# Transformer block with windowed attention, gated convolution and squared-ReLU feed-forward

A Trainium2 kernel in Tile, and a series of changes to it. Each change is traced through the code, then its result is given.

The kernel runs RMS normalisation, windowed attention, a gated convolution branch, their projections and a squared-ReLU feed-forward layer over a 1024 by 1024 activation. `split` cuts an FP32 operand into a high and a low F32R part, and the projection and feed-forward matmuls sum three partial products in PSUM. `weave` interleaves the attention units of one head pair with the QKV tiles of the next (those of the last pair with gate tiles), while `later` puts off part of each QKV evacuation by a count of steps. The later layers use seven-product block multiplications in `product` and direct ones in `plain`, and they pass intermediates through DRAM tiles. `pin` chains all TensorE instructions in code order, `gate` places an instruction behind the latest matmul or transpose written, and the tags of the pools share rings of slots whose tiles are released after their last reader.

## The inputs

The reference program's inputs, by name, type and shape:

~~~text
x: float32 [1, 1024, 1024]
norm1_g: float32 [1024]
w_in: float32 [1024, 6144]
q_norm_g: float32 [64]
k_norm_g: float32 [64]
rel_bias: float32 [16, 513]
conv_w: float32 [3, 1024]
conv_b: float32 [1024]
w_attn_proj: float32 [1024, 1024]
w_conv_proj: float32 [1024, 1024]
w_gate: float32 [1024, 2048]
b_gate: float32 [2048]
w_out: float32 [1024, 1024]
norm2_g: float32 [1024]
w_up: float32 [1024, 4096]
w_down: float32 [4096, 1024]
~~~

## The kernel

This version passes the check below.

~~~python
from contextlib import ExitStack
import concourse.bass as bass
import concourse.tile as tile
from concourse import mybir
from concourse._compat import with_exitstack
from concourse.masks import make_identity
F32 = mybir.dt.float32
F32R = mybir.dt.float32r
AF = mybir.ActivationFunctionType
ALU = mybir.AluOpType
AX = mybir.AxisListType
PSUM = bass.MemoryType.PSUM
DRAM = bass.MemoryType.DRAM
P = 128
S = 1024
D = 1024
NH = 16
DH = 64
FF = 4096
NT = S // P
ND = D // P
HC = 512
EPS = 1e-6
NEG = -1e30
C_BG = 0
C_CW = 16
C_CB = 40
C_GQ = 48
C_GK = 49
C_G1 = 50
C_G2 = 58
NSV = 66
@with_exitstack
def block_kernel(ctx, tc, x, xt, wqkv, wcnv, wgate, wcp, wap, wout, wup, wdown,
                 biasw, svec, out):
    nc = tc.nc
    const = ctx.enter_context(tc.tile_pool(name="const", bufs=1))
    dram = ctx.enter_context(tc.tile_pool(name="dram", bufs=1, space=DRAM))
    sv = const.tile([P, NSV], F32, name="sv")
    nc.scalar.dma_start(sv[:], svec)
    ident = const.tile([P, P], F32, name="ident")
    make_identity(nc, ident)
    ones = const.tile([P, P], F32, name="ones")
    nc.gpsimd.memset(ones[:], 1.0)
    nhalf = const.tile([P, 8], F32, name="nhalf")
    nc.gpsimd.memset(nhalf[:], -0.5)
    gq8 = const.tile([P, 1], F32, name="gq8")
    nc.vector.tensor_scalar(gq8[:], sv[:, C_GQ:C_GQ + 1], DH ** -0.5, None, op0=ALU.mult)
    last = [None]
    def pin(ins):
        if last[0] is not None:
            tc.add_manual_dep(ins.ins, last[0].ins.name, mybir.DependencyInfo(
                mybir.DependencyClass.NoSync, mybir.DependencyReason.DATA), reason="order")
        last[0] = ins
    def matmul(ps, lhsT, rhs, start, stop, chain=False):
        pin(nc.tensor.matmul(ps, lhsT, rhs, start=start, stop=stop, skip_group_check=chain))
    def transpose(o, i):
        pin(nc.tensor.transpose(o, i, ident[:]))
    def split(hi, lo, src):
        return (nc.scalar.copy(hi, src),
                nc.vector.tensor_tensor(lo, src, hi.bitcast(F32), op=ALU.subtract))
    def gate(ins):
        tc.add_manual_dep(ins.ins, last[0].ins.name, mybir.DependencyInfo(
            mybir.DependencyClass.NoSync, mybir.DependencyReason.DATA), reason="order")
        return ins
    def fetch_w(src, shape, name, pool=None):
        raw = (pool or wp[0]).tile([P] + shape, F32, name=f"r_{name}",
                                   tag="xn" if pool else "raw", bufs=2 if pool else wp[2])
        nc.sync.dma_start(raw[:], src)
        return raw
    def split_w(raw, name, gated=False):
        w = wp[0].tile([P, 2] + list(raw.shape[1:]), F32R, name=f"w_{name}", tag="w", bufs=wp[1])
        ins = split(w[:, 0], w[:, 1], raw[:])
        if gated:
            for i in ins:
                gate(i)
        return w
    def load_w(src, shape, name):
        return split_w(fetch_w(src, shape, name), name)
    def load_t(src, name):
        return [load_w(src[u], [4, P], f"{name}_{u}") for u in range(2)]
    def rstd(y, t, v):
        nc.gpsimd.tensor_tensor(y, v, nhalf[:, :v.shape[1]], op=ALU.pow)
        nc.gpsimd.tensor_tensor(t, y, y, op=ALU.mult)
        nc.gpsimd.tensor_tensor(t, t, v, op=ALU.mult)
    turn = [0]
    def bank(name):
        pool, tag = banks[turn[0] % len(banks)]
        turn[0] += 1
        return pool.tile([P, HC], F32, name=name, tag=tag)
    def t_stages(src, mov, evac, name, order=None):
        st = {}
        def load():
            st["w"] = load_t(src, name)
        def mm(c, kt):
            def go():
                if kt == 0:
                    st[c] = bank(f"ps_{name}_{c}")
                w = st["w"][kt % 2]
                for n, (i, j) in enumerate(((0, 0), (1, 0), (0, 1))):
                    matmul(st[c][:], w[:, i, kt // 2, :], mov[c][:, j, kt, :],
                           kt == 0 and n == 0, kt == ND - 1 and n == 2)
                if kt == ND - 1:
                    evac(c, st[c])
            return go
        return load, [[mm(c, kt) for kt in range(ND)] for c in range(2)]
    hpool = ExitStack()
    apool = hpool.enter_context(tc.tile_pool(name="apool", bufs=2))
    hT = [apool.tile([P, 2, ND, HC], F32R, name=f"hT{c}", tag="act") for c in range(2)]
    rr = const.tile([P, 2, NT], F32, name="rr")
    rb = const.tile([P, S], F32, name="rb")
    const.tile([P, 368], F32, name="pad")
    psm = ExitStack()
    psmm = psm.enter_context(tc.tile_pool(name="psmm", bufs=2, space=PSUM))
    banks = [(psmm, "mm")] * 2
    att = ExitStack()
    aws = ExitStack()
    aw = aws.enter_context(tc.tile_pool(name="aw", bufs=2))
    a1 = att.enter_context(tc.tile_pool(name="a1", bufs=2))
    wp = (aw, 6, 2)
    attp = ExitStack()
    pst = attp.enter_context(tc.tile_pool(name="pst", bufs=3, space=PSUM))
    pss = attp.enter_context(tc.tile_pool(name="pss", bufs=1, space=PSUM))
    psv = attp.enter_context(tc.tile_pool(name="psv", bufs=1, space=PSUM))
    aoD = [dram.tile([P, S], F32, name=f"aoD{p}") for p in range(NH // 2)]
    gD = [dram.tile([P, S], F32, name=f"gD{t}") for t in range(16)]
    mcD = [dram.tile([P, S], F32, name=f"mcD{t}") for t in range(ND)]
    yD = [dram.tile([P, S], F32, name=f"yD{t}") for t in range(ND)]
    mD = [dram.tile([P, S], F32, name=f"mD{t}") for t in range(ND)]
    x2D = [dram.tile([P, S], F32, name=f"x2D{t}") for t in range(ND)]
    h2D = [dram.tile([P, S], F32, name=f"h2D{t}") for t in range(ND)]
    uD = [dram.tile([P, S], F32, name=f"uD{t}") for t in range(FF // P)]
    def row_load(pool, st, parts=1, then=None):
        xg = pool.tile([P, ND, P], F32, name=f"xt{st}", tag="xt", bufs=4)
        n = ND // parts
        for i in range(parts):
            nc.sync.dma_start(xg[:, i * n:(i + 1) * n], xt[st, :, i * n:(i + 1) * n])
            if then:
                then(i)
        return xg
    def row_cut(xg, st, parts=1, gated=False, then=None):
        so = (st % 4) * P
        h = hT[st // 4]
        n = ND // parts
        for i in range(parts):
            k = slice(i * n, (i + 1) * n)
            g = sv[:, C_G1 + i * n:C_G1 + (i + 1) * n].unsqueeze(2).to_broadcast([P, n, P])
            ins = (nc.vector.tensor_tensor(xg[:, k], xg[:, k], g, op=ALU.mult),)
            ins += split(h[:, 0, k, so:so + P], h[:, 1, k, so:so + P], xg[:, k])
            if gated:
                for j in ins:
                    gate(j)
            if then:
                then(i)
    def row_scale(pool, sts):
        n, a = len(sts), sts[0]
        w = pool.tile([P, 4, 4], F32, name=f"rw{a}", tag="rw")
        ss, v, y, t = (w[:, i, :n] for i in range(4))
        for st in sts:
            xn = pool.tile([P, D], F32, name=f"xn{st}", tag="xn")
            nc.sync.dma_start(xn[:], x[st * P:(st + 1) * P, :])
            nc.scalar.activation(xn[:], xn[:], AF.Square, accum_out=w[:, 0, st - a:st - a + 1])
        nc.gpsimd.tensor_scalar(v, ss, 1.0 / D, EPS, op0=ALU.mult, op1=ALU.add)
        nc.gpsimd.tensor_scalar(rr[:, 1, a:a + n], v, EPS, None, op0=ALU.mult)
        rstd(y, t, v)
        nc.gpsimd.tensor_scalar(t, t, -0.5, 1.5, op0=ALU.mult, op1=ALU.add)
        nc.gpsimd.tensor_tensor(rr[:, 0, a:a + n], y, t, op=ALU.mult)
    biast = {}
    def load_bias(p, h):
        if p >= NH // 2:
            return
        bt = biast[p, h] = a1.tile([P, 5 * P], F32, name=f"b{p}_{h}", tag="bias")
        nc.sync.dma_start(bt[:], biasw[2 * p + h])
        nc.gpsimd.memset(bt[0:64, 576:640], NEG)
        nc.gpsimd.memset(bt[64:128, 0:64], NEG)
    PA = [slice(0, DH), slice(DH, P)]
    class Pair:
        pass
    def qkv_stages(p):
        c = Pair()
        c.qq, c.k2, c.qn = [None] * 2, [None] * 2, [None] * 2
        c.raw, c.ws = [None] * 4, [None] * 4
        def fetch(u, pool=None):
            c.raw[u] = fetch_w(wqkv[p, u], [2, 384], f"q{p}_{u}", pool)
        def cut(u, gated=True):
            c.ws[u] = split_w(c.raw[u], f"q{p}_{u}", gated)
        def mm(st, dt):
            hf, s4 = st // 4, st % 4
            def go():
                if st == 0 and dt == 0:
                    c.vt = a1.tile([P, NT, 2, 2, DH], F32R, name=f"vt{p}", tag="vt")
                if s4 == 0 and dt == 0:
                    c.qn[hf] = a1.tile([P, 4, 2, P], F32, name=f"qn{p}_{hf}", tag="qn")
                if dt == 0:
                    c.ps = bank(f"psq{p}_{st}")
                def mms(kt, ps, first, end):
                    for i, j in ps:
                        matmul(c.ps[:, :384], hT[hf][:, i, kt, s4 * P:(s4 + 1) * P],
                               c.ws[kt // 2][:, j, kt % 2, :], first and (i, j) == (0, 0),
                               end and (i, j) == (1, 0))
                if p == 0 and st == 0:
                    mms(dt, ((0, 0), (0, 1)), dt == 0, False)
                    if dt == ND - 1:
                        for kt in range(ND):
                            mms(kt, ((1, 0),), False, kt == ND - 1)
                else:
                    mms(dt, ((0, 0), (0, 1), (1, 0)), dt == 0, dt == ND - 1)
                if dt == ND - 1:
                    evac(st, c.ps)
            return go
        def evac(st, ps):
            hf, s4 = st // 4, st % 4
            qk = ps[:, 0:256].rearrange("p (a b) -> p a b", a=4)
            sq = aw.tile([P, 4, DH], F32, name=f"sq{p}_{st}", tag="sq")
            n = 2 if p == 0 else 1
            b, m = st % n, st - st % n
            if b == 0:
                c.qw = a1.tile([P, 3, 4 * n], F32, name=f"qw{p}_{st}", tag=f"qw{n}")
            w = c.qw
            ss, v, y = (w[:, i, 4 * b:4 * b + 4] for i in range(3))
            nc.scalar.square(sq[:], qk)
            nc.vector.tensor_reduce(ss, sq[:], axis=AX.X, op=ALU.add)
            nc.gpsimd.tensor_scalar(v, ss, 1.0 / DH, rr[:, 1, st:st + 1], op0=ALU.mult, op1=ALU.add)
            if b == n - 1:
                va, ya, ta = (w[:, i, :] for i in (1, 2, 0))
                rstd(ya, ta, va)
                nc.gpsimd.tensor_scalar(ta, ta, -0.5, 1.5, op0=ALU.mult, op1=ALU.add)
                nc.gpsimd.tensor_tensor(ya, ya, ta, op=ALU.mult)
            pv = ps[:, 256:384].rearrange("p (h d) -> p h d", h=2)
            vh, vl = c.vt[:, st, :, 0, :], c.vt[:, st, :, 1, :]
            r = rr[:, 0, st:st + 1]
            def values():
                gate(nc.scalar.activation(vh, pv, AF.Copy, scale=r))
                gate(nc.vector.scalar_tensor_tensor(vl, pv, r, vh.bitcast(F32),
                                                    op0=ALU.mult, op1=ALU.subtract))
            def normed():
                gate(nc.vector.tensor_tensor(
                    c.qn[hf][:, s4].rearrange("p a (h d) -> p (a h) d", h=2),
                    qk, y.unsqueeze(2).to_broadcast([P, 4, DH]), op=ALU.mult))
            later(VN[0], values)
            later(QN[0] + 8 * (n - 1 - b), normed)
        def tr_q(hf):
            def go():
                tq = pst.tile([P, HC], F32, name=f"tq{p}_{hf}", tag="tp")
                for s4 in range(4):
                    transpose(tq[:, s4 * P:(s4 + 1) * P], c.qn[hf][:, s4, 0, :])
                hl = a1.tile([P, 2, HC], F32R, name=f"qh{p}_{hf}", tag="qh", bufs=1)
                nc.scalar.activation(hl[:, 0], tq[:], AF.Copy, scale=gq8[:])
                nc.vector.scalar_tensor_tensor(hl[:, 1], tq[:], gq8[:], hl[:, 0].bitcast(F32),
                                               op0=ALU.mult, op1=ALU.subtract)
                c.qq[hf] = [a1.tile([P, 2, HC], F32R, name=f"q{t}{p}_{hf}", tag=f"q{t}")
                            for t in range(2)]
                for t in range(2):
                    for h in range(2):
                        for o in range(2):
                            nc.sync.dma_start(c.qq[hf][t][PA[o], h, :].bitcast(F32),
                                              hl[PA[h], t].bitcast(F32))
            return go
        def tr_k(hf):
            def go():
                tk = pst.tile([P, HC], F32, name=f"tk{p}_{hf}", tag="tp")
                for s4 in range(4):
                    transpose(tk[:, s4 * P:(s4 + 1) * P], c.qn[hf][:, s4, 1, :])
                kh = a1.tile([P, 2, HC], F32R, name=f"kh{p}_{hf}", tag="kh", bufs=1)
                gk = sv[:, C_GK:C_GK + 1]
                nc.scalar.activation(kh[:, 0], tk[:], AF.Copy, scale=gk)
                nc.vector.scalar_tensor_tensor(kh[:, 1], tk[:], gk, kh[:, 0].bitcast(F32),
                                               op0=ALU.mult, op1=ALU.subtract)
                k2 = c.k2[hf] = a1.tile([P, 2, HC], F32R, name=f"k2{p}_{hf}", tag="k2", bufs=3)
                for h in range(2):
                    for t in range(2):
                        nc.sync.dma_start(k2[PA[t], h, :].bitcast(F32), kh[PA[h], t].bitcast(F32))
            return go
        tiles = [[mm(st, dt) for dt in range(ND)] for st in range(NT)]
        return c, fetch, cut, tiles, [[tr_q(hf), tr_k(hf)] for hf in range(2)]
    def skip():
        pass
    def unit_stages(p, c, m, h):
        lo = slice(h * DH, h * DH + DH)
        pr = {}
        def scores(b):
            i = 2 * m + b
            k0, k1 = P * max(0, i - 4), P * (i + 1)
            w = k1 - k0
            qo = (i % 4) * P
            def go():
                sc = pss.tile([P, 2 * HC], F32, name=f"s{p}_{h}_{i}", tag="s")
                for f in range(2):
                    a, e = max(k0, f * HC), min(k1, (f + 1) * HC)
                    if a < e:
                        o = f * HC
                        for t in range(2):
                            matmul(sc[:, a:e], c.qq[i // 4][t][:, h, qo:qo + P],
                                   c.k2[f][:, h, a - o:e - o], t == 0, t == 1)
                pt = a2.tile([P, 5 * P], F32, name=f"p{p}_{h}_{i}", tag="pr", bufs=4)
                sm = a2.tile([P, 3], F32, name=f"sm{p}_{h}_{i}", tag="sm", bufs=4)
                pw = pt[:, :w]
                nc.vector.tensor_tensor_reduce(pw, sc[:, k0:k1], biast[p, h][:, 5 * P - w:], -1.0,
                                               3e38, ALU.add, ALU.min, sm[:, 0:1])
                nc.scalar.activation(pw, pw, AF.Exp, bias=sm[:, 0:1], scale=-1.0,
                                     accum_out=sm[:, 1:2])
                nc.vector.reciprocal(sm[:, 2:3], sm[:, 1:2])
                nc.vector.tensor_scalar(pw, pw, sm[:, 2:3], None, op0=ALU.mult)
                pr[b] = (pt, k0)
                if i == NT - 1:
                    load_bias(p + 1, h)
            return go
        j0 = max(0, 2 * m - 4)
        items = [(j, (0, 1)) for j in range(max(0, 2 * m - 3), 2 * m + 1)]
        if 2 * m - 4 >= 0:
            items.append((2 * m - 4, (0,)))
        items.append((2 * m + 1, (1,)))
        groups, n = [[]], 0
        for it in items:
            if n + len(it[1]) > 4:
                groups.append([])
                n = 0
            groups[-1].append(it)
            n += len(it[1])
        st = {"n": 0}
        def tr(g):
            def go():
                tp = pst.tile([P, HC], F32, name=f"tp{p}_{h}_{m}_{g}", tag="tp")
                n = 0
                for j, bs in groups[g]:
                    for b in bs:
                        src, k0 = pr[b]
                        transpose(tp[:, n * P:(n + 1) * P], src[:, j * P - k0:(j + 1) * P - k0])
                        n += 1
                pt = st[g] = a2.tile([P, 2, HC], F32R, name=f"pt{p}_{h}_{m}_{g}", tag="pt", bufs=3)
                split(pt[:, 0, :n * P], pt[:, 1, :n * P], tp[:, :n * P])
            return go
        def pv(g):
            def go():
                if g == 0:
                    st["av"] = psv.tile([P, 2 * P], F32, name=f"av{p}_{h}_{m}", tag="av")
                av, n = st["av"], 0
                for j, bs in groups[g]:
                    for t in range(2):
                        matmul(av[:, bs[0] * P:(bs[-1] + 1) * P],
                               c.vt[:, j, h].rearrange("p t d -> p (t d)"),
                               st[g][:, t, n * P:(n + len(bs)) * P],
                               st["n"] == 0, st["n"] == 2 * len(items) - 1)
                        st["n"] += 1
                    n += len(bs)
                if g == len(groups) - 1:
                    if m % 2 == 0 and h == 0:
                        c.ao = a2.tile([P, 4 * P], F32, name=f"ao{p}_{m}", tag="ao")
                    tm = a2.tile([DH, 2 * P], F32, name=f"tm{p}_{h}_{m}", tag="tm", bufs=1)
                    nc.scalar.copy(tm[:], av[DH:P, :])
                    nc.vector.tensor_tensor(c.ao[lo, (m % 2) * 2 * P:(m % 2 + 1) * 2 * P],
                                            av[0:DH, :], tm[:], op=ALU.add)
                    if m % 2 and h:
                        nc.sync.dma_start(aoD[p][:, (m // 2) * HC:(m // 2 + 1) * HC], c.ao[:])
            return go
        k = len(groups)
        ts = [tr(g) for g in range(k)] + [skip] * (3 - k)
        vs = [pv(g) for g in range(k)] + [skip] * (3 - k)
        return [scores(0), scores(1)], ts, vs
    now = [0]
    due = {}
    def later(n, f):
        due.setdefault(now[0] + n, []).append(f)
    def step():
        now[0] += 1
        for f in due.pop(now[0], []):
            f()
    def weave(main, fill):
        done = 0
        for n, f in enumerate(main):
            f()
            upto = len(fill) * (n + 1) // len(main)
            for g in fill[done:upto]:
                g()
            done = upto
            step()
    def plan_weights(fetch, cut):
        for n, u, f in ((18, 0, fetch), (18, 1, fetch), (24, 0, cut), (32, 1, cut),
                        (38, 2, fetch), (38, 3, fetch), (60, 2, cut), (62, 3, cut)):
            later(n, lambda f=f, u=u: f(u))
    QN, VN = [7], [9]
    pairs = [qkv_stages(p) for p in range(NH // 2)]
    cur, fetch, cut, tiles, trs = pairs[0]
    with tc.tile_pool(name="ln1", bufs=2) as ln1:
        xs = {0: row_load(ln1, 0, 2, lambda i: [fetch(u, None if i else ln1)
                                                for u in (2 * i, 2 * i + 1)])}
        xs[1] = row_load(ln1, 1)
        row_cut(xs[0], 0, 2, False, lambda i: [cut(u, False) for u in (2 * i, 2 * i + 1)])
        row_scale(ln1, [0])
        row_cut(xs[1], 1)
        xs[2] = row_load(ln1, 2)
        row_scale(ln1, [1, 2])
        xs[3] = row_load(ln1, 3)
        plan_weights(*pairs[1][1:3])
        banks = [(psmm, "mm")] * 2 + [(pst, "tp")] * 3 + [(psmm, "mm")] * 2 + [(psv, "av")]
        for st in range(NT):
            for n, f in enumerate(tiles[st]):
                f()
                if n == 0:
                    if st + 4 < NT:
                        xs[st + 4] = row_load(ln1, st + 4)
                    if st in (1, 3, 5):
                        row_scale(ln1, list(range(st + 2, min(st + 4, NT))))
                if n == 1 and st + 2 < NT:
                    row_cut(xs[st + 2], st + 2, 1, True)
                step()
            if st == 2:
                for h in range(2):
                    load_bias(0, h)
            if st == 5:
                for f in trs[0]:
                    f()
        QN[0], VN[0] = 5, 1
        turn[0] = 0
        banks = [(psmm, "mm")] * 2
    dg = [None]
    def diag(st):
        def go():
            if st == 0:
                dg[0] = a1.tile([P, NT, P], F32, name="dg", tag="qh", bufs=1)
            gate(nc.vector.tensor_scalar(dg[0][:, st, :], ident[:], rr[:, 0, st:st + 1], None,
                                         op0=ALU.mult))
        return go
    def spread_rows(c):
        def go():
            ps = pst.tile([P, HC], F32, name=f"rb{c}", tag="tp")
            for s4 in range(4):
                matmul(ps[:, s4 * P:(s4 + 1) * P], ones[:], dg[0][:, 4 * c + s4, :], True, True)
            nc.scalar.copy(rb[:, c * HC:(c + 1) * HC], ps[:])
        return go
    att2 = ExitStack()
    a2 = att2.enter_context(tc.tile_pool(name="a2", bufs=2, side="right"))
    def gate_parts(t):
        def ev(c, ps):
            g = aw.tile([P, HC], F32, name=f"gp{t}_{c}", tag="sq", bufs=2)
            nc.vector.tensor_tensor(g[:], ps[:], rb[:, c * HC:(c + 1) * HC], op=ALU.mult)
            nc.sync.dma_start(gD[t][:, c * HC:(c + 1) * HC], g[:])
        return t_stages(wgate[t // 2, 2 * (t % 2):2 * (t % 2) + 2], hT, ev, f"g{t}")
    def gate_stages(t):
        load, halves = gate_parts(t)
        halves[0][0] = (lambda f: lambda: (load(), f()))(halves[0][0])
        return halves[0] + halves[1]
    prev = None
    NG = 5
    for p in range(NH // 2):
        nxt = None
        if p + 1 < NH // 2:
            nxt, fetch, cut, tiles, ntrs = pairs[p + 1]
            if p + 2 < NH // 2:
                plan_weights(*pairs[p + 2][1:3])
            fl = sum(tiles, [])
            fill = (fl[:10] + trs[1][:1] + fl[10:14] + trs[1][1:] + fl[14:42] + ntrs[0][:1]
                    + fl[42:46] + ntrs[0][1:] + fl[46:])
            if p == 0:
                for st in range(NT):
                    fill.insert(fill.index(fl[20 + st]), diag(st))
                for c in range(2):
                    fill.insert(fill.index(fl[31 + 3 * c]), spread_rows(c))
        else:
            gs = sum([gate_stages(t) for t in range(NG)], [])
            fill = gs[:10] + trs[1][:1] + gs[10:14] + trs[1][1:] + gs[14:]
            ntrs = None
        main = []
        for m in range(4):
            for h in range(2):
                u = unit_stages(p, cur, m, h)
                if prev is not None:
                    t, v = prev[1], prev[2]
                    main += [u[0][0], t[0], t[1], u[0][1], t[2], v[0], v[1], v[2]]
                else:
                    main += [u[0][0], skip, skip, u[0][1]] + [skip] * 4
                prev = u
        if nxt is None:
            t, v = prev[1], prev[2]
            main += [t[0], t[1], v[0], t[2], v[1], v[2]]
        weave(main, fill)
        cur, trs = nxt, ntrs
    att2.close()
    attp.close()
    att.close()
    psm.close()
    ps8 = ctx.enter_context(tc.tile_pool(name="ps8", bufs=8, space=PSUM))
    banks = [(ps8, "x")]
    class Work:
        def __init__(self, name, e, stg, tt, side="right"):
            self.n = (e, stg, tt)
            self.pool = ctx.enter_context(tc.tile_pool(name=name, bufs=1, side=side))
        def e(self, name):
            return self.pool.tile([P, HC], F32, name=name, tag="e", bufs=self.n[0])
        def stg(self, name):
            return self.pool.tile([P, S], F32, name=name, tag="stg", bufs=self.n[1])
        def tt(self, name):
            return self.pool.tile([P, HC], F32, name=name, tag="tt", bufs=self.n[2])
    bw = Work("bw", 4, 2, 3)
    wk = ctx.enter_context(tc.tile_pool(name="wk", bufs=1, side="right"))
    jss = ExitStack()
    jsr = jss.enter_context(tc.tile_pool(name="jsr", bufs=1, side="right"))
    PROD = {1: ("a11", 0), 2: ("a12", 1), 3: ("s4", 2), 4: ("a22", 6), 5: ("s1", 3),
            6: ("s2", 4), 7: ("s3", 5)}
    ORDER = (1, 2, 6, 7, 5, 4, 3)
    def etile(name):
        return bw.e(name)
    def slot(pool, j, name, fetch):
        b = []
        for r in range(2):
            src = bw.stg(f"b{name}{j}_{r}")
            fetch(src[:], 2 * j + r)
            b.append([src[:, cols(c)] for c in range(2)])
        o = pool[0].tile([P, 7, 2, HC], F32R, name=f"o{name}{j}", tag=pool[1])
        def put(i, x):
            split(o[:, i, 0, :], o[:, i, 1, :], x)
        def minus(i, x, y):
            t = bw.tt(f"t{name}{j}_{i}")
            nc.vector.tensor_tensor(t[:], x, y, op=ALU.subtract)
            put(i, t[:])
            return t[:]
        put(0, b[0][0])
        t1 = minus(3, b[0][1], b[0][0])
        put(1, b[1][0])
        t2 = minus(4, b[1][1], t1)
        put(2, b[1][1])
        minus(5, b[1][1], b[0][1])
        minus(6, b[1][0], t2)
        return o
    def from_dram(tiles, first=0):
        return lambda dst, kt: nc.sync.dma_start(dst, tiles[first + kt][:])
    def cols(c):
        return slice(c * HC, (c + 1) * HC)
    def weights(src, name):
        a = {}
        for n, k in enumerate(("a11", "a12", "a21", "a22")):
            a[k] = fetch_w(src[n], [4, P], f"{name}_{k}")
        w = {i: split_w(a[PROD[i][0]], f"{name}_{i}") for i in (1, 2)}
        for k, x, y, op in (("s1", "a21", "a22", ALU.add), ("s2", "s1", "a11", ALU.subtract),
                            ("s3", "a11", "a21", ALU.subtract), ("s4", "a12", "s2", ALU.subtract)):
            if k in ("s1", "s2"):
                a[k] = wk.tile([P, 4, P], F32, name=f"{name}_{k}", tag="ss", bufs=2)
            else:
                a[k] = a[{"s3": "a21", "s4": "a12"}[k]]
            nc.vector.tensor_tensor(a[k][:], a[x][:], a[y][:], op=op)
        for i in ORDER[2:]:
            w[i] = split_w(a[PROD[i][0]], f"{name}_{i}")
        return w
    def mms(ps, w, o, i, j, start, stop, chain):
        x = o[j]
        for n, (u, v) in enumerate(((0, 0), (1, 0), (0, 1))):
            matmul(ps[:], w[i][:, u, j, :], x[:, PROD[i][1], v, :], start and n == 0,
                   stop and n == 2, chain)
    def snap(ps, name):
        e = etile(name)
        nc.scalar.copy(e[:], ps[:])
        return e
    def product(src, o, name, ev, wide=None, w=None):
        w = w or weights(src, name)
        if not wide:
            a = bank(f"pa_{name}")
            def whole(ps, i, start, stop):
                for j in range(4):
                    mms(ps, w, o, i, j, start and j == 0, stop and j == 3, True)
            whole(a, 1, True, True)
            if ev.sums:
                ev.add(0, 0, a, True, False)
            else:
                s1 = snap(a, f"s1_{name}")
            c = bank(f"pc_{name}")
            whole(c, 2, True, True)
            if ev.sums:
                ev.add(0, 0, c, False, True)
            else:
                ev.put(0, 0, c, s1)
            whole(a, 6, False, True)
            if ev.sums:
                ev.add(1, 0, a, True, False)
            else:
                u2 = snap(a, f"u2_{name}")
            b = bank(f"pb_{name}")
            whole(b, 7, True, True)
            if ev.sums:
                ev.add(1, 1, b, True, False)
            else:
                s7 = snap(b, f"s7_{name}")
            whole(a, 5, False, True)
            if ev.sums:
                ev.add(1, 1, a, False, True)
            else:
                ev.put(1, 1, a, s7)
            whole(b, 4, False, True)
            if ev.sums:
                ev.add(1, 0, b, False, True)
            else:
                ev.put(1, 0, b, u2)
            whole(a, 3, False, True)
            if ev.sums:
                ev.add(0, 1, a, True, True)
            else:
                ev.put(0, 1, a, None)
            return
        ps = {}
        for n, j in enumerate(wide):
            for i in ORDER:
                if n == 0:
                    ps[i] = bank(f"p{i}_{name}")
                mms(ps[i], w, o, i, j, n == 0, n == 3, False)
        s1 = snap(ps[1], f"s1_{name}")
        u2, u4 = etile(f"u2_{name}"), etile(f"u4_{name}")
        nc.vector.tensor_tensor(u2[:], ps[6][:], s1[:], op=ALU.add)
        if ev.sums:
            ev.add(0, 0, ps[2], True, False)
            ev.add(0, 0, s1, False, True)
        else:
            ev.put(0, 0, ps[2], s1)
        nc.vector.tensor_tensor(u4[:], ps[5][:], u2[:], op=ALU.add)
        nc.vector.tensor_tensor(u2[:], ps[7][:], u2[:], op=ALU.add)
        if not ev.sums:
            v = etile(f"u5_{name}")
            nc.vector.tensor_tensor(v[:], ps[7][:], u4[:], op=ALU.add)
        for (r, cc), p, e in (((0, 1), 3, u4), ((1, 0), 4, u2)):
            if ev.sums:
                ev.add(r, cc, ps[p], True, False)
                ev.add(r, cc, e, False, True)
            else:
                ev.put(r, cc, ps[p], e)
        if ev.sums:
            ev.add(1, 1, ps[7], True, False)
            ev.add(1, 1, u4, False, True)
        else:
            ev.put(1, 1, None, v)
    class Put:
        sums = False
        def __init__(self, put):
            self.put = put
    class Add:
        sums = True
        def __init__(self, add):
            self.add = add
    def total(ps, e):
        if ps is None or e is None:
            return ps or e
        nc.vector.tensor_tensor(e[:], ps[:], e[:], op=ALU.add)
        return e
    def times(out, ps, e, x):
        v = total(ps, e)
        nc.vector.tensor_tensor(out, v[:], x, op=ALU.mult)
    def value(out, ps, e):
        if ps is None or e is None:
            nc.scalar.copy(out, (ps or e)[:])
        else:
            nc.vector.tensor_tensor(out, ps[:], e[:], op=ALU.add)
    def phase(jobs, o, leave, first, half=None, then=None):
        for n, (src, name, ev) in enumerate(jobs):
            product(src, o, name, ev, (0, 1, 2, 3) if n == 0 else
                    leave if n == len(jobs) - 1 else None, None if n else first)
            if n == half:
                then()
    def fetch_h(d, kt):
        nc.sync.dma_start(d.rearrange("p (s q) -> p s q", s=NT),
                          xt[:, :, kt, :].rearrange("s p q -> p s q"))
        nc.vector.scalar_tensor_tensor(d, d, sv[:, C_G1 + kt:C_G1 + kt + 1], rb[:],
                                       op0=ALU.mult, op1=ALU.mult)
    ho = [None] * 4
    ho[0] = slot((jsr, "js"), 0, "h", fetch_h)
    gst = {t: gate_parts(t) for t in range(NG, 8)}
    for t in range(NG, 8):
        gst[t][0]()
    wp = (wk, 7, 5)
    first = weights(wgate[4], "g4")
    for c in range(2):
        for t in range(NG, 8):
            for f in gst[t][1][c]:
                f()
        ho[c + 1] = slot((apool, "act"), c + 1, "h", fetch_h)
    aws.close()
    jls = ExitStack()
    jsl = jls.enter_context(tc.tile_pool(name="jsl", bufs=1))
    ho[3] = slot((jsl, "js"), 3, "h", fetch_h)
    def gate_job(i):
        def put(r, c, ps, e):
            g = total(ps, e)
            if g is ps:
                g = snap(ps, f"gp{i}_{r}{c}")
            nc.sync.dma_start(gD[2 * i + r][:, cols(c)], g[:])
        return wgate[i], f"g{i}", Put(put)
    cvs = ExitStack()
    cv = cvs.enter_context(tc.tile_pool(name="cv", bufs=1))
    def conv_jobs(i):
        st = {}
        def put_c(r, c, ps, e):
            if "u" not in st:
                st["u"] = cv.tile([P, 2, S + 2], F32, name=f"u{i}", tag="u")
                nc.gpsimd.memset(st["u"][:, :, 0:2], 0.0)
            value(st["u"][:, r, 2 + c * HC:2 + (c + 1) * HC], ps, e)
        def put_x(r, c, ps, e):
            u = st["u"][:, r, 2 + c * HC:2 + (c + 1) * HC]
            times(u, ps, e, u)
            st["n"] = st.get("n", 0) + 1
            if st["n"] == 4:
                y = st["y"] = cv.tile([P, 2, S], F32, name=f"y{i}", tag="y")
                for q in range(2):
                    t = 2 * i + q
                    cw = [sv[:, C_CW + 8 * n + t:C_CW + 8 * n + t + 1] for n in range(3)]
                    nc.scalar.activation(y[:, q], st["u"][:, q, 2:], AF.Identity, scale=cw[2],
                                         bias=sv[:, C_CB + t:C_CB + t + 1])
                    for n in (1, 0):
                        nc.vector.scalar_tensor_tensor(y[:, q], st["u"][:, q, n:n + S], cw[n],
                                                       y[:, q], op0=ALU.mult, op1=ALU.add)
        def put_b(r, c, ps, e):
            y = st["y"][:, r, cols(c)]
            times(y, ps, e, y)
            nc.sync.dma_start(yD[2 * i + r][:, cols(c)], y)
        return [(wcnv[k, i], f"{n}{i}", Put(f))
                for k, n, f in ((1, "c", put_c), (2, "x", put_x), (0, "b", put_b))]
    jobs = [gate_job(4)] + sum([conv_jobs(i) for i in range(4)], [])
    jobs += [gate_job(i) for i in range(5, 8)]
    phase(jobs, ho, (0, 3, 1, 2), first)
    cvs.close()
    jls.close()
    hpool.close()
    jss.close()
    nw = ctx.enter_context(tc.tile_pool(name="nw", bufs=1))
    ssq = nw.tile([P, S], F32, name="ssq")
    sp = nw.tile([P, S], F32, name="sp")
    def ktile(pool, name):
        return pool.tile([P, 2, S], F32R, name=name, tag="kt", bufs=8)
    def ktiles(pool, name, tiles, first=0):
        out = []
        for k in range(ND):
            src = bw.stg(f"b{name}{k}")
            nc.sync.dma_start(src[:], tiles[first + k][:])
            o = ktile(pool, f"{name}{k}")
            split(o[:, 0, :], o[:, 1, :], src[:])
            out.append(o)
        return out
    def plain(src, o, name, ev, lead=3, then=None):
        def group(ts, outer):
            w = {t: [load_w(src[t // 2, 2 * (t % 2) + u], [4, P], f"{name}{t}_{u}")
                     for u in range(2)] for t in ts}
            ps = {}
            if callable(ops[0]):
                ops[0] = ops[0]()
            o = ops[0]
            def mm(t, c, kt):
                if kt == 0:
                    ps[t, c] = bank(f"ps_{name}{t}_{c}")
                for n, (i, v) in enumerate(((0, 0), (1, 0), (0, 1))):
                    matmul(ps[t, c][:], w[t][kt % 2][:, i, kt // 2, :], o[kt][:, v, cols(c)],
                           kt == 0 and n == 0, kt == ND - 1 and n == 2)
                if kt == ND - 1:
                    ev(t, c, ps[t, c])
            if outer:
                for kt in range(ND):
                    for t in ts:
                        for c in range(2):
                            mm(t, c, kt)
            else:
                for t in ts:
                    for c in range(2):
                        for kt in range(ND):
                            mm(t, c, kt)
        ops = [o]
        group(list(range(lead)), True)
        if then:
            then()
        for t in range(lead, ND):
            group([t], t == ND - 1)
    kas, kbs = ExitStack(), ExitStack()
    kta = kas.enter_context(tc.tile_pool(name="kta", bufs=1, side="right"))
    ktb = kbs.enter_context(tc.tile_pool(name="ktb", bufs=1))
    def gate_of(t, c):
        g = bw.e(f"gl{t}_{c}")
        nc.sync.dma_start(g[:], gD[t][:, cols(c)])
        nc.scalar.activation(g[:], g[:], AF.Sigmoid, bias=sv[:, C_BG + t:C_BG + t + 1])
        return g
    ak = []
    def ev_cp(t, c, ps):
        g = gate_of(ND + t, c)
        nc.vector.tensor_tensor(g[:], ps[:], g[:], op=ALU.mult)
        nc.sync.dma_start(mcD[t][:, cols(c)], g[:])
    plain(wcp, lambda: ktiles(kta, "yk", yD), "cp", ev_cp, 2,
          lambda: ak.extend(ktiles(ktb, "ak", aoD)))
    mk = [None] * ND
    def ev_ap(t, c, ps):
        if c == 0:
            mk[t] = ktile(kta, f"mk{t}")
        g = gate_of(t, c)
        mc = bw.stg(f"mc{t}_{c}")[:, :HC]
        nc.sync.dma_start(mc, mcD[t][:, cols(c)])
        nc.vector.tensor_tensor(g[:], ps[:], g[:], op=ALU.mult)
        nc.vector.tensor_tensor(g[:], g[:], mc, op=ALU.add)
        split(mk[t][:, 0, cols(c)], mk[t][:, 1, cols(c)], g[:])
    plain(wap, ak, "ap", ev_ap)
    nc.vector.tensor_scalar(sp[:], rb[:], 1.0, None, op0=ALU.add)
    nc.vector.reciprocal(sp[:], sp[:])
    nc.vector.tensor_tensor(sp[:], sp[:], rb[:], op=ALU.mult)
    kbs.close()
    jls = ExitStack()
    jul = jls.enter_context(tc.tile_pool(name="jul", bufs=2))
    xos = ExitStack()
    xo = xos.enter_context(tc.tile_pool(name="xo", bufs=4))
    h2o = [None] * 4
    def ev_out(t, c, ps):
        a = xo.tile([P, HC], F32, name=f"x{t}_{c}", tag="x")
        nc.sync.dma_start(a.rearrange("p (s q) -> p s q", s=4),
                          xt[4 * c:4 * c + 4, :, t, :].rearrange("s p q -> p s q"))
        nc.vector.tensor_tensor(a[:], ps[:], a[:], op=ALU.add)
        nc.sync.dma_start(x2D[t][:, cols(c)], a[:])
        h = bw.e(f"h{t}_{c}")
        nc.vector.scalar_tensor_tensor(h[:], a[:], sv[:, C_G2 + t:C_G2 + t + 1],
                                       sp[:, cols(c)], op0=ALU.mult, op1=ALU.mult)
        nc.sync.dma_start(h2D[t][:, cols(c)], h[:])
        if t == 0:
            nc.scalar.square(ssq[:, cols(c)], a[:])
        else:
            nc.scalar.square(a[:], a[:])
            nc.vector.tensor_tensor(ssq[:, cols(c)], ssq[:, cols(c)], a[:], op=ALU.add)
        if c == 1 and t in (1, 3):
            h2o[t // 2] = slot((jul, "js"), t // 2, "n", from_dram(h2D))
    plain(wout, mk, "o", ev_out)
    first = weights(wup[0], "u0")
    xos.close()
    kas.close()
    jrs = ExitStack()
    jur = jrs.enter_context(tc.tile_pool(name="jur", bufs=2, side="right"))
    for j in range(2, 4):
        h2o[j] = slot((jur, "js"), j, "n", from_dram(h2D))
    def up_job(i):
        def put(r, c, ps, e):
            t = 2 * i + r
            e = total(ps, e)
            if e is ps:
                e = snap(ps, f"ur{t}_{c}")
            nc.vector.scalar_tensor_tensor(e[:], e[:], 0.0, e[:], op0=ALU.max, op1=ALU.mult)
            nc.sync.dma_start(uD[t][:, cols(c)], e[:])
        return wup[i], f"u{i}", Put(put)
    ms = rb
    def mean_square():
        for c in range(2):
            ps = bank(f"ss2_{c}")
            matmul(ps[:], ones[:], ssq[:, cols(c)], True, True)
            m = ms[:, cols(c)]
            nc.vector.tensor_scalar(m, ps[:], 1.0 / D, EPS, op0=ALU.mult, op1=ALU.add)
            for _ in range(2):
                nc.vector.tensor_tensor(m, m, sp[:, cols(c)], op=ALU.mult)
            nc.vector.reciprocal(m, m)
    phase([up_job(i) for i in range(16)], h2o, (2, 3, 0, 1), first, 7, mean_square)
    jls.close()
    jrs.close()
    ktd = ctx.enter_context(tc.tile_pool(name="ktd", bufs=1, side="right"))
    acc = [[None] * 2 for _ in range(ND)]
    def ktile(pool, name):
        return pool.tile([P, 2, S], F32R, name=name, tag="kt", bufs=NKD)
    NKD = 12
    accp = ctx.enter_context(tc.tile_pool(name="accp", bufs=1))
    acc = [accp.tile([P, S], F32, name=f"acc{t}") for t in range(ND)]
    for k in range(4):
        def uk(k=k):
            return ktiles(ktd, f"uk{k}_", uD, 8 * k)
        def ev_d(t, c, ps):
            a = acc[t][:, cols(c)]
            if k == 0:
                nc.scalar.copy(a, ps[:])
            else:
                nc.vector.tensor_tensor(a, ps[:], a, op=ALU.add)
            if k == 3:
                x2 = bw.e(f"xr{t}_{c}")
                nc.sync.dma_start(x2[:], x2D[t][:, cols(c)])
                nc.vector.tensor_tensor(a, a, ms[:, cols(c)], op=ALU.mult)
                nc.vector.tensor_tensor(a, a, x2[:], op=ALU.add)
                nc.sync.dma_start(out[t * P:(t + 1) * P, cols(c)], a)
        plain(wdown[k], uk if k == 0 else uk(), f"d{k}_", ev_d, 3 if k else 2)
def _layout(inputs):
    import numpy as np
    g = {k: np.asarray(v) for k, v in inputs.items()}
    c = np.ascontiguousarray
    w_in = g["w_in"]
    w = w_in[:, :3072].reshape(4, 2, P, 3, 8, P).transpose(4, 0, 2, 1, 3, 5)
    wqkv = c(w).reshape(8, 4, P, 2, 384)
    def pairs(a):
        n = a.shape[1] // 256
        return c(a.reshape(4, 2, P, n, 2, P).transpose(3, 4, 1, 2, 0, 5)).reshape(n, 4, P, 4, P)
    wcnv = np.stack([pairs(w_in[:, 3072 + 1024 * i:4096 + 1024 * i]) for i in range(3)])
    wdown = np.stack([pairs(g["w_down"][1024 * i:1024 * i + 1024]) for i in range(4)])
    xt = c(g["x"][0].reshape(8, P, 8, P).transpose(0, 3, 2, 1))
    idx = np.clip(np.arange(P)[:, None] - np.arange(5 * P)[None, :] + 512, -256, 256) + 256
    biasw = c(g["rel_bias"][:, idx])
    sv = np.concatenate([
        g["b_gate"].reshape(16, P).T,
        g["conv_w"].reshape(24, P).T,
        g["conv_b"].reshape(8, P).T,
        np.tile(g["q_norm_g"], 2)[:, None],
        np.tile(g["k_norm_g"], 2)[:, None],
        g["norm1_g"].reshape(8, P).T,
        g["norm2_g"].reshape(8, P).T], axis=1)
    return {
        "x": c(g["x"][0]), "xt": xt, "wqkv": wqkv, "wcnv": c(wcnv), "wgate": pairs(g["w_gate"]),
        "wcp": pairs(g["w_conv_proj"]), "wap": pairs(g["w_attn_proj"]),
        "wout": pairs(g["w_out"]), "wup": pairs(g["w_up"]), "wdown": c(wdown),
        "biasw": biasw, "svec": c(sv),
    }
def kernel(**inputs):
    import concourse.bacc as _bacc
    from concourse.bass_utils import run_bass_kernel_spmd as _run
    nc = _bacc.Bacc("TRN2", target_bir_lowering=False, num_devices=1,
                     dynamic_dma_scratch_size=1024)
    arrays, args = {}, []
    for name, a in _layout(inputs).items():
        arrays[f"in_{name}_dram"] = a
        args.append(nc.dram_tensor(f"in_{name}_dram", a.shape, mybir.dt.from_np(a.dtype),
                                   kind="ExternalInput").ap())
    args.append(nc.dram_tensor("out_0_dram", (D, S), F32, kind="ExternalOutput").ap())
    with tile.TileContext(nc) as tc:
        block_kernel(tc, *args)
    r = _run(nc, [arrays], core_ids=[0])
    import numpy as np
    return np.ascontiguousarray(r.results[0]["out_0_dram"].T)[None]
~~~

## The check

Each version is built for the chip and then run in the instruction-level simulator with its race detector on. The run must end, and the outputs must be finite and agree with the reference within bounds. A version can fail by a data race (a PSUM bank conflict among them), a semaphore race, a deadlock, NaN or inf, wrong values, a read of memory that it has not written, or a refusal by the build. The simulator fills memory that was never written with NaN and refuses most reads of bytes that still belong to an earlier tile. Tile gives a tile its slot at its first write; tiles of one tag take their slots in the order in which the code first writes them, while other ready work may be reordered; a deadlock over slots is found when the kernel is built.

## Change 1, to the kernel above

~~~diff
--- before.py
+++ after.py
@@ -441,7 +441,7 @@
         halves[0][0] = (lambda f: lambda: (load(), f()))(halves[0][0])
         return halves[0] + halves[1]
     prev = None
-    NG = 5
+    NG = 4
     for p in range(NH // 2):
         nxt = None
         if p + 1 < NH // 2:
@@ -491,7 +491,7 @@
             return self.pool.tile([P, S], F32, name=name, tag="stg", bufs=self.n[1])
         def tt(self, name):
             return self.pool.tile([P, HC], F32, name=name, tag="tt", bufs=self.n[2])
-    bw = Work("bw", 4, 2, 3)
+    bw = Work("bw", 4, 3, 3)
     wk = ctx.enter_context(tc.tile_pool(name="wk", bufs=1, side="right"))
     jss = ExitStack()
     jsr = jss.enter_context(tc.tile_pool(name="jsr", bufs=1, side="right"))
@@ -660,12 +660,16 @@
     ho = [None] * 4
     ho[0] = slot((jsr, "js"), 0, "h", fetch_h)
     gst = {t: gate_parts(t) for t in range(NG, 8)}
-    for t in range(NG, 8):
+    for t in range(NG, 5):
         gst[t][0]()
-    wp = (wk, 7, 5)
+        for f in gst[t][1][0] + gst[t][1][1]:
+            f()
+    for t in range(5, 8):
+        gst[t][0]()
+    wp = (wk, 9, 5)
     first = weights(wgate[4], "g4")
     for c in range(2):
-        for t in range(NG, 8):
+        for t in range(5, 8):
             for f in gst[t][1][c]:
                 f()
         ho[c + 1] = slot((apool, "act"), c + 1, "h", fetch_h)
@@ -732,11 +736,13 @@
         return out
     def plain(src, o, name, ev, lead=3, then=None):
         def group(ts, outer):
-            w = {t: [load_w(src[t // 2, 2 * (t % 2) + u], [4, P], f"{name}{t}_{u}")
-                     for u in range(2)] for t in ts}
+            w = {}
+            for t in ts:
+                w[t] = [load_w(src[t // 2, 2 * (t % 2) + u], [4, P], f"{name}{t}_{u}")
+                        for u in range(2)]
+                if callable(ops[0]):
+                    ops[0] = ops[0]()
             ps = {}
-            if callable(ops[0]):
-                ops[0] = ops[0]()
             o = ops[0]
             def mm(t, c, kt):
                 if kt == 0:
@@ -771,11 +777,17 @@
         nc.scalar.activation(g[:], g[:], AF.Sigmoid, bias=sv[:, C_BG + t:C_BG + t + 1])
         return g
     ak = []
+    def row_factor():
+        gate(nc.vector.tensor_scalar(sp[:], rb[:], 1.0, None, op0=ALU.add))
+        gate(nc.vector.reciprocal(sp[:], sp[:]))
+        gate(nc.vector.tensor_tensor(sp[:], sp[:], rb[:], op=ALU.mult))
     def ev_cp(t, c, ps):
+        if t == 5 and c:
+            row_factor()
         g = gate_of(ND + t, c)
         nc.vector.tensor_tensor(g[:], ps[:], g[:], op=ALU.mult)
         nc.sync.dma_start(mcD[t][:, cols(c)], g[:])
-    plain(wcp, lambda: ktiles(kta, "yk", yD), "cp", ev_cp, 2,
+    plain(wcp, lambda: ktiles(kta, "yk", yD), "cp", ev_cp, 1,
           lambda: ak.extend(ktiles(ktb, "ak", aoD)))
     mk = [None] * ND
     def ev_ap(t, c, ps):
@@ -788,9 +800,6 @@
         nc.vector.tensor_tensor(g[:], g[:], mc, op=ALU.add)
         split(mk[t][:, 0, cols(c)], mk[t][:, 1, cols(c)], g[:])
     plain(wap, ak, "ap", ev_ap)
-    nc.vector.tensor_scalar(sp[:], rb[:], 1.0, None, op0=ALU.add)
-    nc.vector.reciprocal(sp[:], sp[:])
-    nc.vector.tensor_tensor(sp[:], sp[:], rb[:], op=ALU.mult)
     kbs.close()
     jls = ExitStack()
     jul = jls.enter_context(tc.tile_pool(name="jul", bufs=2))
@@ -841,7 +850,7 @@
             for _ in range(2):
                 nc.vector.tensor_tensor(m, m, sp[:, cols(c)], op=ALU.mult)
             nc.vector.reciprocal(m, m)
-    phase([up_job(i) for i in range(16)], h2o, (2, 3, 0, 1), first, 7, mean_square)
+    phase([up_job(i) for i in range(16)], h2o, (1, 2, 3, 0), first, 7, mean_square)
     jls.close()
     jrs.close()
     ktd = ctx.enter_context(tc.tile_pool(name="ktd", bufs=1, side="right"))
~~~

The change moves gate tile `g4` out of the last weave and runs it whole before `ho[1]` is rebuilt, enlarges the `stg` and `w` rings, loads operands after the first weights in `plain`, moves the `sp` computation into `ev_cp`, and reorders `leave`. Two things are to be checked: whether `g4` through `g7` take the six `w` slots of `aw` without a circular wait, and whether `row_factor` completes `sp` from `rb` before `ev_out` reads it.

`load_t` makes two `w` tiles per gate tile, and `wp` is still `(aw, 6, 2)` here, so `g4` to `g7` ask six slots for eight tiles. `g4` takes two and runs `gst[t][1][0] + gst[t][1][1]`, 48 matmuls, before `g5` is loaded. `g5` and `g6` take the other four, and `g7` needs the pair of `g4`. That pair's last readers are already written, `pin` puts them ahead of all later TensorE work, and besides their own weights they need only `hT` and two of eight `ps8` banks. So `g7` gets its slots, and `g5` to `g7` hold exactly six through both values of `c`. `ho[1]` waits for readers of `hT[0]`, all written before it.

`ev_cp` is called once per `t` and `c`, so `if t == 5 and c:` runs `row_factor` once. Its three VectorE operations leave `rb / (1 + rb)` in `sp`, and each `gate` points back to a written matmul. `rb` is overwritten, as `ms`, only in `mean_square`. `plain(wout, mk, "o", ev_out)` is written later, so its reads depend on the finished `sp`.

Verdict: it passes the check.

Result: the version passed the check.

## Change 2, on top of change 1

~~~diff
--- before.py
+++ after.py
@@ -669,7 +669,7 @@
     wp = (wk, 9, 5)
     first = weights(wgate[4], "g4")
     for c in range(2):
-        for t in range(5, 8):
+        for t in range(NG, 8):
             for f in gst[t][1][c]:
                 f()
         ho[c + 1] = slot((apool, "act"), c + 1, "h", fetch_h)
@@ -875,7 +875,7 @@
                 nc.vector.tensor_tensor(a, a, ms[:, cols(c)], op=ALU.mult)
                 nc.vector.tensor_tensor(a, a, x2[:], op=ALU.add)
                 nc.sync.dma_start(out[t * P:(t + 1) * P, cols(c)], a)
-        plain(wdown[k], uk if k == 0 else uk(), f"d{k}_", ev_d, 3 if k else 2)
+        plain(wdown[k], uk if k == 0 else uk(), f"d{k}_", ev_d, 3 if k else 1)
 def _layout(inputs):
     import numpy as np
     g = {k: np.asarray(v) for k, v in inputs.items()}
~~~

The change starts the per-half gate loop at `NG` instead of 5, after tile 4 has already been run once, and lowers the first `wdown` group's `lead` from 2 to 1. Two things are to be checked: whether the `w` tiles of every `gst` entry can stay live through that loop within the six slots of `aw`, and whether the first `wdown` group has its `uk` operands before its matmuls.

`gst[4]` keeps one pair of `w` tiles in `st["w"]`, loaded once. The first loop runs both its halves, and `for t in range(NG, 8):` with `NG = 4` runs them again, so the pair's last reader becomes the repeated `c = 1` half. The loads are made under `wp = (aw, 6, 2)`: `g4`, `g5` and `g6` hold all six slots, and the first split of `g7` waits for one.

Each of the six is read by its tile's `c = 1` half. `pin` chains matmuls in code order, so that loop's first `c = 1` matmul, that of `g4`, stands behind the `c = 0` matmuls of `g7`. Those read the `w` tile that has no slot. The split waits for a slot, the slot for `c = 1`, `c = 1` for `g7` at `c = 0`, and that for the split. `ho[1]` stalls too, because `hT[0]` keeps its `act` slot until `g7` has read it.

At the second place, `group` with `lead` 1 loads tile 0's two weights, calls `uk` and sets `o = ops[0]` before any matmul. The build stops at the circle.

Verdict: it deadlocks.

Result: the version deadlocked.

~~~text
DeadlockException: Deadlock detected!
Tile w_g7_0_7082 (needed by I-7083, InstTensorCopy from kernel.py::60) is waiting for a slot of tag 'w' of pool 'aw' (bufs=6); all of that tag's slots are held by w_g4_0_6996, w_g4_1_7001, w_g5_0_7062, w_g5_1_7067, w_g6_0_7072, w_g6_1_7077.
Tile bh2_1_7381 (needed by I-7382, InstDMACopy from kernel.py::656) is waiting for a slot of tag 'stg' of pool 'bw' (bufs=3); all of that tag's slots are held by bh1_0_7237, bh1_1_7240, bh2_0_7378.
Tile oh1_7243 (needed by I-7244, InstTensorCopy from kernel.py::60) is waiting for a slot of tag 'act' of pool 'apool' (bufs=2); all of that tag's slots are held by hT0_76, hT1_77.
[cut]
~~~

## Change 3, on top of change 1

~~~diff
--- before.py
+++ after.py
@@ -68,9 +68,12 @@
                                    tag="xn" if pool else "raw", bufs=2 if pool else wp[2])
         nc.sync.dma_start(raw[:], src)
         return raw
+    opening = []
     def split_w(raw, name, gated=False):
         w = wp[0].tile([P, 2] + list(raw.shape[1:]), F32R, name=f"w_{name}", tag="w", bufs=wp[1])
         ins = split(w[:, 0], w[:, 1], raw[:])
+        if not opening:
+            opening.append(ins[1])
         if gated:
             for i in ins:
                 gate(i)
@@ -138,6 +141,9 @@
             if then:
                 then(i)
         return xg
+    def behind(ins, first):
+        tc.add_manual_dep(ins.ins, first.ins.name, mybir.DependencyInfo(
+            mybir.DependencyClass.NoSync, mybir.DependencyReason.DATA), reason="order")
     def row_cut(xg, st, parts=1, gated=False, then=None):
         so = (st % 4) * P
         h = hT[st // 4]
@@ -436,10 +442,16 @@
             nc.vector.tensor_tensor(g[:], ps[:], rb[:, c * HC:(c + 1) * HC], op=ALU.mult)
             nc.sync.dma_start(gD[t][:, c * HC:(c + 1) * HC], g[:])
         return t_stages(wgate[t // 2, 2 * (t % 2):2 * (t % 2) + 2], hT, ev, f"g{t}")
+    gst = {t: gate_parts(t) for t in range(8)}
     def gate_stages(t):
-        load, halves = gate_parts(t)
-        halves[0][0] = (lambda f: lambda: (load(), f()))(halves[0][0])
-        return halves[0] + halves[1]
+        halves = gst[t][1]
+        first = halves[0][0]
+        def go():
+            if t == 0:
+                gst[0][0]()
+            gst[t + 1][0]()
+            first()
+        return [go] + halves[0][1:] + halves[1]
     prev = None
     NG = 4
     for p in range(NH // 2):
@@ -659,12 +671,11 @@
                                        op0=ALU.mult, op1=ALU.mult)
     ho = [None] * 4
     ho[0] = slot((jsr, "js"), 0, "h", fetch_h)
-    gst = {t: gate_parts(t) for t in range(NG, 8)}
     for t in range(NG, 5):
-        gst[t][0]()
+        gst[t + 1][0]()
         for f in gst[t][1][0] + gst[t][1][1]:
             f()
-    for t in range(5, 8):
+    for t in range(6, 8):
         gst[t][0]()
     wp = (wk, 9, 5)
     first = weights(wgate[4], "g4")
@@ -734,40 +745,47 @@
             split(o[:, 0, :], o[:, 1, :], src[:])
             out.append(o)
         return out
-    def plain(src, o, name, ev, lead=3, then=None):
-        def group(ts, outer):
-            w = {}
+    def plain(src, o, name, ev, lead=3, then=None, final=False):
+        early = callable(o)
+        ops = [o]
+        def fetch(t):
+            return [fetch_w(src[t // 2, 2 * (t % 2) + u], [4, P], f"{name}{t}_{u}")
+                    for u in range(2)]
+        def cut(t, raw, gated):
+            return [split_w(r, f"{name}{t}_{u}", gated) for u, r in enumerate(raw)]
+        def group(ts, order, w, ahead=None):
+            nxt = None
             for t in ts:
-                w[t] = [load_w(src[t // 2, 2 * (t % 2) + u], [4, P], f"{name}{t}_{u}")
-                        for u in range(2)]
+                if t not in w:
+                    w[t] = cut(t, fetch(t), False)
                 if callable(ops[0]):
                     ops[0] = ops[0]()
             ps = {}
             o = ops[0]
-            def mm(t, c, kt):
+            if ahead:
+                raw = fetch(ahead)
+            for n, (t, c, kt) in enumerate(order):
                 if kt == 0:
                     ps[t, c] = bank(f"ps_{name}{t}_{c}")
-                for n, (i, v) in enumerate(((0, 0), (1, 0), (0, 1))):
+                for m, (i, v) in enumerate(((0, 0), (1, 0), (0, 1))):
                     matmul(ps[t, c][:], w[t][kt % 2][:, i, kt // 2, :], o[kt][:, v, cols(c)],
-                           kt == 0 and n == 0, kt == ND - 1 and n == 2)
+                           kt == 0 and m == 0, kt == ND - 1 and m == 2)
                 if kt == ND - 1:
                     ev(t, c, ps[t, c])
-            if outer:
-                for kt in range(ND):
-                    for t in ts:
-                        for c in range(2):
-                            mm(t, c, kt)
-            else:
-                for t in ts:
-                    for c in range(2):
-                        for kt in range(ND):
-                            mm(t, c, kt)
-        ops = [o]
-        group(list(range(lead)), True)
+                if ahead and n == 3:
+                    nxt = {ahead: cut(ahead, raw, True)}
+            return nxt or {}
+        ts = list(range(lead))
+        w = group(ts, [(t, c, kt) for kt in range(ND) for t in ts for c in range(2)], {},
+                  lead if early else None)
         if then:
             then()
         for t in range(lead, ND):
-            group([t], t == ND - 1)
+            if t == ND - 1 and not final:
+                order = [(t, c, kt) for kt in range(ND) for c in range(2)]
+            else:
+                order = [(t, c, kt) for c in range(2) for kt in range(ND)]
+            w = group([t], order, w, t + 1 if early and t < ND - 1 else None)
     kas, kbs = ExitStack(), ExitStack()
     kta = kas.enter_context(tc.tile_pool(name="kta", bufs=1, side="right"))
     ktb = kbs.enter_context(tc.tile_pool(name="ktb", bufs=1))
@@ -867,15 +885,24 @@
             a = acc[t][:, cols(c)]
             if k == 0:
                 nc.scalar.copy(a, ps[:])
-            else:
+            elif k < 3:
                 nc.vector.tensor_tensor(a, ps[:], a, op=ALU.add)
-            if k == 3:
+            if k == 2:
                 x2 = bw.e(f"xr{t}_{c}")
                 nc.sync.dma_start(x2[:], x2D[t][:, cols(c)])
                 nc.vector.tensor_tensor(a, a, ms[:, cols(c)], op=ALU.mult)
                 nc.vector.tensor_tensor(a, a, x2[:], op=ALU.add)
-                nc.sync.dma_start(out[t * P:(t + 1) * P, cols(c)], a)
-        plain(wdown[k], uk if k == 0 else uk(), f"d{k}_", ev_d, 3 if k else 2)
+            if k == 3:
+                e = bw.e(f"xl{t}_{c}")
+                n = 2 if t == ND - 1 and c else 1
+                for q in range(n):
+                    f = slice(q * HC // n, (q + 1) * HC // n)
+                    g = slice(c * HC + f.start, c * HC + f.stop)
+                    nc.vector.tensor_tensor(e[:, f], ps[:, f], ms[:, g], op=ALU.mult)
+                    nc.vector.tensor_tensor(e[:, f], e[:, f], acc[t][:, g], op=ALU.add)
+                    nc.sync.dma_start(out[t * P:(t + 1) * P, g], e[:, f])
+        plain(wdown[k], uk if k == 0 else uk(), f"d{k}_", ev_d, 3 if k else 1,
+              None, k == 3)
 def _layout(inputs):
     import numpy as np
     g = {k: np.asarray(v) for k, v in inputs.items()}
~~~

The change loads each gate tile's weights one tile ahead, prefetches and gates weights inside `plain`, and adds the residual at `k == 2`, so the last `wdown` block writes `out` from `e`. Two things are to be checked: whether the weights loaded ahead find `raw` and `w` slots whose earlier readers are already issued, and whether `acc` and the scaled last block sum to the same `out` values.

`go` loads tile `t + 1` before tile `t` runs, and at `t == 0` tile 0 as well; the later loops add `g5`, `g6` and `g7`, so each tile is loaded once. The four weights of the last head pair were read in the weave before. With two `w` tiles each and six slots in `aw`, `g3` and its successors reuse the pair of three tiles back: `g5` that of `g2`, `g6` that of `g3`, `g7` that of `g4`, whose matmuls are all written by then. In `plain`, `early` holds for `wcp` and the first `wdown`. `raw = fetch(ahead)` takes two of five slots whose earlier tiles are split. The `cut` at `n == 3` makes four live tiles in nine `w` slots, and its `gate` points back to a written matmul.

Blocks 0 to 2 sum into each `acc` half, and `k == 2` makes it `(d0 + d1 + d2) * ms + x2`. At `k == 3`, `e` is `d3 * ms` plus that half, which equals `(d0 + d1 + d2 + d3) * ms + x2`. The final half's two slices of 256 columns cover 512.

Verdict: it passes the check.

Result: the version passed the check.

## Change 4, on top of change 3

~~~diff
--- before.py
+++ after.py
@@ -113,8 +113,7 @@
     rr = const.tile([P, 2, NT], F32, name="rr")
     rb = const.tile([P, S], F32, name="rb")
     const.tile([P, 368], F32, name="pad")
-    psm = ExitStack()
-    psmm = psm.enter_context(tc.tile_pool(name="psmm", bufs=2, space=PSUM))
+    psmm = ctx.enter_context(tc.tile_pool(name="psmm", bufs=2, space=PSUM))
     banks = [(psmm, "mm")] * 2
     att = ExitStack()
     aws = ExitStack()
@@ -152,6 +151,8 @@
             k = slice(i * n, (i + 1) * n)
             g = sv[:, C_G1 + i * n:C_G1 + (i + 1) * n].unsqueeze(2).to_broadcast([P, n, P])
             ins = (nc.vector.tensor_tensor(xg[:, k], xg[:, k], g, op=ALU.mult),)
+            if then and i:
+                behind(ins[0], opening[0])
             ins += split(h[:, 0, k, so:so + P], h[:, 1, k, so:so + P], xg[:, k])
             if gated:
                 for j in ins:
@@ -226,9 +227,22 @@
             ss, v, y = (w[:, i, 4 * b:4 * b + 4] for i in range(3))
             nc.scalar.square(sq[:], qk)
             nc.vector.tensor_reduce(ss, sq[:], axis=AX.X, op=ALU.add)
-            nc.gpsimd.tensor_scalar(v, ss, 1.0 / DH, rr[:, 1, st:st + 1], op0=ALU.mult, op1=ALU.add)
-            if b == n - 1:
-                va, ya, ta = (w[:, i, :] for i in (1, 2, 0))
+            va, ya, ta = (w[:, i, :] for i in (1, 2, 0))
+            if p == 0:
+                nc.vector.tensor_scalar(v, ss, 1.0 / DH, rr[:, 1, st:st + 1], op0=ALU.mult,
+                                        op1=ALU.add)
+                if b:
+                    nc.gpsimd.tensor_tensor(ya, va, nhalf[:], op=ALU.pow)
+                    def newton():
+                        gate(nc.vector.tensor_tensor(ta, ya, va, op=ALU.mult))
+                        gate(nc.vector.scalar_tensor_tensor(ta, ta, -0.5, ya, op0=ALU.mult,
+                                                            op1=ALU.mult))
+                        gate(nc.vector.scalar_tensor_tensor(ya, ta, 1.5, ya, op0=ALU.add,
+                                                            op1=ALU.mult))
+                    later(5, newton)
+            else:
+                nc.gpsimd.tensor_scalar(v, ss, 1.0 / DH, rr[:, 1, st:st + 1], op0=ALU.mult,
+                                        op1=ALU.add)
                 rstd(ya, ta, va)
                 nc.gpsimd.tensor_scalar(ta, ta, -0.5, 1.5, op0=ALU.mult, op1=ALU.add)
                 nc.gpsimd.tensor_tensor(ya, ya, ta, op=ALU.mult)
@@ -409,14 +423,14 @@
                         row_scale(ln1, list(range(st + 2, min(st + 4, NT))))
                 if n == 1 and st + 2 < NT:
                     row_cut(xs[st + 2], st + 2, 1, True)
+                if st == 6 and n in (3, 5):
+                    trs[0][n // 5]()
                 step()
             if st == 2:
                 for h in range(2):
                     load_bias(0, h)
-            if st == 5:
-                for f in trs[0]:
-                    f()
-        QN[0], VN[0] = 5, 1
+        QN[0], VN[0] = 7, 1
+        later(20, lambda: QN.__setitem__(0, 5))
         turn[0] = 0
         banks = [(psmm, "mm")] * 2
     dg = [None]
@@ -490,9 +504,9 @@
     att2.close()
     attp.close()
     att.close()
-    psm.close()
-    ps8 = ctx.enter_context(tc.tile_pool(name="ps8", bufs=8, space=PSUM))
-    banks = [(ps8, "x")]
+    ps6 = ctx.enter_context(tc.tile_pool(name="ps6", bufs=6, space=PSUM))
+    banks = [(ps6, "x")] * 6 + [(psmm, "mm")] * 2
+    turn[0] = 0
     class Work:
         def __init__(self, name, e, stg, tt, side="right"):
             self.n = (e, stg, tt)
~~~

The change keeps `psmm` open beside a six-bank `ps6`, moves the first pair's reciprocal-root arithmetic largely to `nc.vector` with a deferred `newton`, issues `trs[0]` during row tile 6, and delays `normed` early in the weave. Two things are to be checked: whether `newton` is issued before each `normed` that reads `y`, and whether `normed` is issued before a later tile needs its `psmm` slot.

`evac` of first-pair tile `st` runs when `now[0]` is 8·st + 7. For an odd tile at count T, `later(5, newton)` is due at T + 5 and its `normed` at T + 7. The even tile filed its own 8 counts earlier with 7 + 8, so that too is due at T + 7. `newton` is written first for each of the four tile pairs; for tiles 6 and 7 the counts are 68 and 70. Both halves of `va` are written before the `pow` at `b == 1`.

Tile 6 holds a `psmm` slot; its `values` runs at 64 and its `normed` at 70. The first weave spreads 78 fill items over 64 main items, so `fl[8]` asks for that slot at count 71. Pair 1's tiles 0 and 1 are evacuated at 70 and 78, their `normed` runs at 77 and 85, and tiles 2 and 3 take the slots at 79 and 90. From 84 `QN` is 5, while a slot is wanted again no sooner than 7 counts after its evacuation. `trs[0]` runs at 51 and 53, past 38, where `qn[0]` is complete. After the weaves `banks` cycles over six `ps6` and two `psmm` slots, eight as before, and a wide product takes seven, all read before it returns.

Verdict: it passes the check.

Result: the version passed the check.

## Change 5, on top of change 3

~~~diff
--- before.py
+++ after.py
@@ -113,8 +113,7 @@
     rr = const.tile([P, 2, NT], F32, name="rr")
     rb = const.tile([P, S], F32, name="rb")
     const.tile([P, 368], F32, name="pad")
-    psm = ExitStack()
-    psmm = psm.enter_context(tc.tile_pool(name="psmm", bufs=2, space=PSUM))
+    psmm = ctx.enter_context(tc.tile_pool(name="psmm", bufs=2, space=PSUM))
     banks = [(psmm, "mm")] * 2
     att = ExitStack()
     aws = ExitStack()
@@ -152,6 +151,8 @@
             k = slice(i * n, (i + 1) * n)
             g = sv[:, C_G1 + i * n:C_G1 + (i + 1) * n].unsqueeze(2).to_broadcast([P, n, P])
             ins = (nc.vector.tensor_tensor(xg[:, k], xg[:, k], g, op=ALU.mult),)
+            if then and i:
+                behind(ins[0], opening[0])
             ins += split(h[:, 0, k, so:so + P], h[:, 1, k, so:so + P], xg[:, k])
             if gated:
                 for j in ins:
@@ -226,9 +227,22 @@
             ss, v, y = (w[:, i, 4 * b:4 * b + 4] for i in range(3))
             nc.scalar.square(sq[:], qk)
             nc.vector.tensor_reduce(ss, sq[:], axis=AX.X, op=ALU.add)
-            nc.gpsimd.tensor_scalar(v, ss, 1.0 / DH, rr[:, 1, st:st + 1], op0=ALU.mult, op1=ALU.add)
-            if b == n - 1:
-                va, ya, ta = (w[:, i, :] for i in (1, 2, 0))
+            va, ya, ta = (w[:, i, :] for i in (1, 2, 0))
+            if p == 0:
+                nc.vector.tensor_scalar(v, ss, 1.0 / DH, rr[:, 1, st:st + 1], op0=ALU.mult,
+                                        op1=ALU.add)
+                if b:
+                    nc.gpsimd.tensor_tensor(ya, va, nhalf[:], op=ALU.pow)
+                    def newton():
+                        gate(nc.vector.tensor_tensor(ta, ya, va, op=ALU.mult))
+                        gate(nc.vector.scalar_tensor_tensor(ta, ta, -0.5, ya, op0=ALU.mult,
+                                                            op1=ALU.mult))
+                        gate(nc.vector.scalar_tensor_tensor(ya, ta, 1.5, ya, op0=ALU.add,
+                                                            op1=ALU.mult))
+                    later(5, newton)
+            else:
+                nc.gpsimd.tensor_scalar(v, ss, 1.0 / DH, rr[:, 1, st:st + 1], op0=ALU.mult,
+                                        op1=ALU.add)
                 rstd(ya, ta, va)
                 nc.gpsimd.tensor_scalar(ta, ta, -0.5, 1.5, op0=ALU.mult, op1=ALU.add)
                 nc.gpsimd.tensor_tensor(ya, ya, ta, op=ALU.mult)
@@ -490,9 +504,9 @@
     att2.close()
     attp.close()
     att.close()
-    psm.close()
-    ps8 = ctx.enter_context(tc.tile_pool(name="ps8", bufs=8, space=PSUM))
-    banks = [(ps8, "x")]
+    ps6 = ctx.enter_context(tc.tile_pool(name="ps6", bufs=6, space=PSUM))
+    banks = [(ps6, "x")] * 6 + [(psmm, "mm")] * 2
+    turn[0] = 0
     class Work:
         def __init__(self, name, e, stg, tt, side="right"):
             self.n = (e, stg, tt)
~~~

The change moves most of the first pair's reciprocal-root arithmetic to `nc.vector` with a deferred `newton`, orders part of `row_cut` behind the first weight split, and keeps `psmm` open beside a six-bank `ps6`. Two things are to be checked: whether `newton` finishes `ya` before either `normed` of its tile pair reads it, and whether the rotation over `ps6` and `psmm` always reaches a slot whose readers are already issued.

`evac` of first-pair tile `st` runs when `now[0]` is 8·st + 7. At an odd tile, count T, `pow` fills all eight columns of `ya`, `newton` is due at T + 5, and with `QN` at 7 that tile's `normed` is due at T + 7. The even tile filed 7 + 8 one tile before, which gives the same count. For tiles 6 and 7 these are 68 and 70; setting `QN[0]` to 5 at 64 leaves entries already in `due` alone. In `row_cut`, `then(0)` fills `opening` before `behind` uses it at `i == 1`, and the edge points back to a weight split that reads no `xg`.

`turn[0] = 0` starts a cycle of six `ps6` and two `psmm` entries, so each `bank` call finds a slot once the tile of eight calls before is read. `g4` makes calls 0 and 1, `g5` to `g7` calls 2 to 7, each evacuated at its last `kt`. The first wide product makes calls 8 to 14, onto banks already evacuated. Its seven are read before it returns; later products take three or seven, and `plain` groups at most six.

Verdict: it passes the check.

Result: the version passed the check.
